# A change to a kernel

A Trainium2 kernel in raw Bass. Each change is traced through the code before it is run; then its result is given, and at the end why.

## The inputs

From the reference program:

~~~python
D_MODEL = 1024
BATCH = 1
SEQ = 512
DEPTH = 2
GRID_W = 64
CTX_LEN = 256
EPS = 1e-6
POOL_WINDOWS = (2, 4, 8, 16)
POOL_GROUPS = len(POOL_WINDOWS)
POOL_GROUP_DIM = D_MODEL // 8
POOL_WIDTH = POOL_GROUPS * POOL_GROUP_DIM
SGU_HEADS = 4
SGU_HEAD_DIM = D_MODEL // 8
SGU_WIDTH = SGU_HEADS * SGU_HEAD_DIM
CHUNK = 128
AB_IN = 2 * POOL_WIDTH + 3 * SGU_WIDTH
AB_MIX = POOL_WIDTH + SGU_WIDTH
FNET_HEADS = 4
FNET_HEAD_DIM = D_MODEL // 8
FNET_WIDTH = FNET_HEADS * FNET_HEAD_DIM
MLA_HEADS = 8
QK_NOPE = 64
QK_ROPE = 32
V_DIM = 64
Q_LORA = D_MODEL // 4
KV_LORA = D_MODEL // 8
MLA_WIDTH = MLA_HEADS * V_DIM
CD_IN = 2 * FNET_WIDTH + Q_LORA + KV_LORA + QK_ROPE + MLA_WIDTH
CD_MIX = FNET_WIDTH + MLA_WIDTH
ROPE_AXIS = QK_ROPE // 2
ROPE_BASE = 10000.0
Q_BLOCK = 128
ALPHA = (2 * DEPTH) ** 0.25
BETA = (8 * DEPTH) ** -0.25
N_EVEN = (DEPTH + 1) // 2
N_ODD = DEPTH // 2
DEPTH_2 = 1
MEM_LEN = 256
NEG_INF = -1e30
CONV_WIDTH = 512
CONV_KERNEL = 31
NSA_HEADS = 8
def setup_inputs(seed=0):
    out = dict(first_inputs(seed))
    for name, value in second_inputs(seed + 1).items():
        if name != "x":
            out[name + "_2"] = value
    return out
def setup_inputs(seed=0):
    import zlib
    import numpy as np
    out = dict(_drawn_inputs(seed))
    spreads = {}
    factors = {'ctx': 8.0,
     'c_ctx': 8.0,
     'ab_b_mod': 8.0,
     'ab_pool_scale': 8.0,
     'ab_sgu_b': 8.0,
     'ab_ln_b': 5.016,
     'cd_b_mod': 8.0,
     'cd_q_norm': 8.0,
     'cd_kv_norm': 8.0,
     'cd_w_q_up': 8.0,
     'cd_w_kv_up': 4.739,
     'cd_ln_b': 4.885,
     'mix_norm_g_2': 6.101,
     'conv_dw_b_2': 3.562,
     'conv_ln_g_2': 6.211,
     'conv_ln_b_2': 7.481,
     'cmp_pos_2': 8.0,
     'cmp_b1_2': 8.0,
     'cmp_b2_2': 8.0,
     'mem_q_norm_g_2': 8.0,
     'mem_kv_norm_g_2': 8.0,
     'peer_norm_g_2': 8.0,
     'peer_w_q_2': 4.14,
     'peer_sub_keys_2': 4.157,
     'peer_u_2': 4.603,
     'peer_v_2': 4.144,
     'final_norm_g_2': 2.823}
    for name, (base, spread) in spreads.items():
        noise = np.random.default_rng([zlib.crc32(name.encode()), seed]).standard_normal(out[name].shape)
        drawn = base * np.exp(spread * noise) if base else spread * noise
        out[name] = __import__('jax').numpy.asarray(drawn.astype(out[name].dtype))
    for name, factor in factors.items():
        out[name] = (out[name] * factor).astype(out[name].dtype)
    return out
~~~

## The kernel

This version passes the check below. Parts that the changes do not touch are left out, as marked.

~~~python
import numpy as np
import concourse.bass as bass
from concourse import mybir
from contextlib import ExitStack
D, L, LC, P = 1024, 512, 256, 128
T = L + LC
KC = D // P
EPS = 1e-6
ALPHA = 4 ** 0.25
NEG = -1e30
SEGS = [(0, L), (L, LC)]
POOL_WINDOWS = (2, 4, 8, 16)
# ... lines 13 to 19 left out
HL = L // 2
# ... lines 21 to 63 left out
class Jobs:
# ... lines 65 to 67 left out
    def take(self, bank):
        self.uses[bank] += 1
        return bank, self.uses[bank]
    def turn(self, n, avoid=()):
        out = []
        for _ in range(n):
            while self.next in avoid:
                self.next = (self.next + 1) % 8
            out.append(self.take(self.next))
# ... lines 77 to 80 left out
def build(nc, a, out):
# ... lines 82 to 88 left out
    with ctx:
# ... lines 90 to 92 left out
        arena = ctx.enter_context(nc.sbuf_tensor("arena", [P, 195 * KB + 64], fp32))
# ... lines 94 to 99 left out
        def area(kb, *shape, dt=None):
            n = int(np.prod(shape))
            v = arena[:, int(kb * KB):int(kb * KB) + n]
            if dt is not None:
                v = v.bitcast(dt)
            if len(shape) == 2:
                v = v.rearrange("p (a b) -> p a b", b=shape[1])
            elif len(shape) == 3:
                v = v.rearrange("p (a b c) -> p a b c", b=shape[1], c=shape[2])
            elif len(shape) == 4:
                v = v.rearrange("p (a b c d) -> p a b c d", b=shape[1], c=shape[2], d=shape[3])
            return v
# ... lines 112 to 123 left out
        X = area(48, KC, T)
        H = area(72, KC, T)
        SQ = H
        A_tok = area(96, 6, 512)
        V_tok = area(108, 6, 512)
        GA = area(120, 4, T)
        GB = area(132, 4, T)
        MIX1 = area(120, 8, T)
        U1 = area(144, 4, T)
# ... lines 133 to 136 left out
        RS1 = area(170, T)
        D1 = area(72, 4, T)
        SUM1 = area(144, T)
        SUM2 = area(96, L)
        MODR_AB = area(144, 2 * D)
        MODR_GATE = area(191, D)
        MODR_CD = area(96, 3 * D)
        KT = area(96, HEADS, T)
        QT = area(120, HEADS, L)
# ... lines 146 to 153 stand in the diff
        MIX2 = area(148, 8, L)
        CQ = area(164, 2, L)
        CKV = area(168, T)
        KR = area(173, T)
        DFTC = area(176, 256)
        WQUP = area(177, 2, 768)
        WKVUP = area(183, D)
        ROPE = area(187, 2, L)
        RTMP = area(191, L)
        NEWTON = ctx.enter_context(nc.sbuf_tensor("newton", [P, 1024], fp32))
        PB = area(80, 2, T)
# ... lines 165 to 171 stand in the diff
        QR = area(104, 4, L)
        KC2 = area(112, 2, 2, L)
        KS = area(120, L)
        KW = area(122, L)
        VSW = area(124, 4, 256)
        CMPW1 = area(128, 2, 16, P)
        UC = area(144, 4, L + TAPS - 1)
        CA = area(153, 4, L)
        CACC = area(161, 4, L)
# ... lines 181 to 204 left out
        MEMT = X[:, :, L:T]
# ... lines 206 to 208 left out
        HM = area(72, 2, KC, HL)
        SQA = area(72, KC, HL)
        RSM2 = area(120, L)
        RSA = area(169, HL)
        MQ = area(96, 2, KC, HL)
        MO = MQ
        MP = area(160, 2, 2, LC)
        MPT = area(164, 2, 2, HL)
        RSM = area(192, LC)
        HA = area(96, KC, HL)
        HB = area(104, KC, HL)
        XB = area(112, KC, HL)
# ... lines 221 to 226 left out
        PQ = area(168, 4, HL)
        S4 = area(172, 4, 256)
        SQB = area(32, 4, HL)
        SUMA = area(168, HL)
        SUMB = area(36, HL)
        VARB = area(37, HL)
        TMPB = area(38, HL)
        RSB = area(39, HL)
# ... lines 235 to 291 left out
        names = """w_used small_loaded inputs_loaded const_ready dve_step cond_ready mod_ab_ready mod_cd_ready
            h1_dve h1_act x_scaled sgu_stats sgu_var sgu_sqrt vn_ready ug_ready ab_const_loaded residual
            centered squared rstd_ready scaled norm_ready h_ready fft_const_loaded mla_const_loaded
# ... lines 295 to 299 left out
        S = {n: sem(n) for n in names}
        row_full = [sem(f"row_full{i}") for i in range(len(ROW_KB))]
        def bank(j, n=512, lo=0, p0=0, p1=P):
            return psum[p0:p1, j[0] * 512 + lo:j[0] * 512 + lo + n]
# ... lines 304 to 308 left out
        def full(eng, j):
            eng.wait_ge(bank_full[j[0]], j[1])
        def freed(ins, j):
            ins.then_inc(bank_free[j[0]], 1)
# ... lines 313 to 318 left out
        J = Jobs()
# ... lines 320 to 332 left out
        j_ln_ab = [mean_ab, J.turn(2)]
# ... lines 334 to 344 left out
        j_dft2 = J.turn(4)
        j_fnet = J.turn(4)
# ... lines 347 to 358 left out
        for i in range(N1):
            j_s1[i] = J.take(2 * (i % 2))
            j_pt1[i] = J.take(4)
            if i % 8 == 0:
                j_o1[i // 8] = J.take(6 + (i // 8) % 2)
# ... lines 364 to 391 left out
        for jj in range(4):
            j_o2[jj] = J.take(6 + jj % 2)
            j_cs[jj] = J.take(5)
            j_cpt[jj] = J.take(5)
        j_ln_cv_var = J.take(5)
        for i in range(64):
            j_s2[i] = J.take(i % 2)
            j_pt2[i] = J.take(3 + i % 2)
        j_mk += [J.take(2) for _ in range(4)]
        j_mv = [J.take(2)]
        j_ln_cv = [[J.take(2)], [j_ln_cv_var]]
        j_mv += [J.take(2)]
        J.align()
        j_rms_mq = J.turn(1)
        j_out2 = J.turn(8, [j_rms_mq[0][0]])
        j_mv += J.turn(2)
        j_mq = [[J.take(6 + c % 2) for c in range(8)]]
        j_mq.append([J.take(6 + c % 2) for c in range(4)])
        j_s3 = [[J.take(h % 2) for h in range(4)]]
        j_pt3 = [[J.take(2 + h % 2) for h in range(4)]]
        j_o3 = [[J.take(4 + h % 2) for h in range(4)]]
# ... lines 413 to 423 stand in the diff
        for hp in range(2, HEADS2):
            j_pq.append(J.take(4))
            j_sc.append(J.take(4))
        j_s3.append([J.take(5) for _ in range(4)])
        j_pt3.append([J.take(6) for _ in range(4)])
        j_o3.append([J.take(7) for _ in range(4)])
        j_mo.append([J.take(5 + c % 2) for c in range(8)])
        j_rms_pe.append(J.take(7))
        j_tx.append([J.take(k) for k in (5, 6, 5, 6)])
        j_th.append([J.take(k) for k in (7, 5, 6, 7)])
# ... lines 434 to 439 left out
        def _(sp):
# ... lines 441 to 443 left out
            def load(b, slot):
                sp.dma_start(slots[slot].rearrange("p a k m -> p (a k m)"), a["weights"][b, :, :])\
                  .then_inc(w_full[slot], 16)
# ... lines 447 to 451 left out
            for b in range(N_RING):
# ... lines 453 to 458 left out
                load(b, BLOCK_SLOT[b])
# ... lines 460 to 472 left out
        def _(pe):
# ... lines 474 to 529 left out
            for half in range(2):
                w = weights("ab_in", half)
                for t in range(6):
# ... lines 533 to 536 left out
                    for k in range(KC):
                        if (half, t) == (0, 0):
                            pe.wait_ge(S["h1_dve"], k + 1)
                        ins = mm(bank(j), H[:, k, t * P:(t + 1) * P], w[:, :, k, :], start=(k == 0), stop=(k == KC - 1))
                    done(ins, j)
                release_block(j)
            for b in range(3):
                w = weights("ab_in", 2 + b)
                for c in range(4):
                    for s, (lo, n) in enumerate(SEGS):
                        feat(j_ab_feat[8 * b + 2 * c + s], w[:, c, :, :], H, lo, n)
# ... lines 548 to 582 left out
            chunk_sum(j_ln_ab[0][0], SUM1[:, 0:L], L, 15)
            chunk_sum(j_ln_ab[0][1], SUM1[:, L:T], LC, 16)
            modulation_rows("cd_mod_hi", j_mod_cd_rows[3:6], range(0, 3))
            norm_sum(j_ln_ab[1][0], SQ, 0, L, KC, S["squared"], 0)
            modulation_columns(j_mod_cd_rows, j_mod_cd[0], MODR_CD)
            norm_sum(j_ln_ab[1][1], SQ, L, LC, KC, S["squared"], KC)
            w = weights("cd_in", 0)
            for c in range(2):
                feat(j_cq[c], w[:, c, :, :], H, 0, L, ready=0 if c == 0 else None)
            for s, (lo, n) in enumerate(SEGS):
                if s == 1:
                    pe.wait_ge(S["h_ready"], 16)
                feat(j_ckv[s], w[:, 2, :, :], H, lo, n)
                feat(j_kr[s], w[:, 3, :, :], H, lo, n, m=32)
            release_block(j_kr[1])
            for b, jobs in ((1, j_fin), (2, j_fg), (3, j_dg)):
                w = weights("cd_in", b)
                for c in range(4):
                    feat(jobs[c], w[:, c, :, :], H, 0, L)
# ... lines 602 to 608 left out
            for s, (lo, n) in enumerate(SEGS):
                claim(pe, j_lora[1 + s])
                done(mm(bank(j_lora[1 + s], n), ones[:, :], LSQ[:, lo:lo + n], start=True, stop=True), j_lora[1 + s])
            pe.wait_ge(S["fft_const_loaded"], 48)
            read_out(pe, j_fin)
            for t in range(4):
                for hp in range(2):
                    j = j_dft1[2 * t + hp]
                    claim(pe, j)
                    for q in range(2):
                        ins = mm(bank(j, 256, 256 * q), F_IN[:, 2 * hp + q, t * P:(t + 1) * P], DFTC[:, :],
                                 start=True, stop=True)
                    done(ins, j)
            read_out(pe, j_dft1)
            for h in range(4):
# ... lines 624 to 637 stand in the diff
            claim(pe, j_krr[0])
            done(mm(bank(j_krr[0], L, p1=32), RROT[0:32, 0:32], KR[0:32, 0:L], start=True, stop=True), j_krr[0])
            pe.wait_ge(S["lora_ready"], 4)
            def rotary_partner(h):
                read_out(pe, [j_qup[h]])
                claim(pe, j_qrr[h])
                done(mm(bank(j_qrr[h], p0=64, p1=96), RROT[64:96, 0:32], QT[64:96, h, :], start=True, stop=True), j_qrr[h])
            for h in range(8):
                claim(pe, j_qup[h])
                for k in range(2):
# ... lines 648 to 661 left out
            def scores1(i):
# ... lines 663 to 669 left out
                done(mm(bank(j, 256, 512), QT[0:QK, h, qt * P:(qt + 1) * P], KT[0:QK, h, 512:T], start=True, stop=True), j)
# ... lines 671 to 705 left out
            read_out(pe, j_fnet + j_o1)
# ... lines 707 to 735 left out
            for b, jobs in ((0, j_ca), (1, j_cb), (2, j_q2), (3, j_k2)):
                w = weights("in2", b)
                for c in range(4):
                    feat(jobs[c], w[:, c, :, :], H, 0, L, ready=16 if (b, c) == (0, 0) else None)
                release_block(jobs[3])
            w = weights("in2", 4)
            for t in range(4):
                if t == 2:
                    read_out(pe, j_q2 + j_k2)
                    for c in range(4):
                        claim(pe, j_qr2[c])
                        done(mm(bank(j_qr2[c]), RMAT[:, :], QN[:, c, :], start=True, stop=True), j_qr2[c])
                    for c, src in enumerate((KS, KW)):
                        claim(pe, j_kr2[c])
                        done(mm(bank(j_kr2[c]), RMAT[:, :], src[:, :], start=True, stop=True), j_kr2[c])
# ... lines 751 to 757 stand in the diff
                j = j_hid[kv]
                claim(pe, j)
                for lp in range(16):
                    src = KC2[:, kv, :, 2 * lp:2 * lp + 16 * (N_CMP - 1) + 1:16]
                    ins = mm(bank(j, 2 * N_CMP), CMPW1[:, kv, lp, :], src, start=(lp == 0), stop=(lp == 15))
                done(ins, j)
            read_out(pe, j_hid)
            claim(pe, j_kct[0])
            for g in range(2):
# ... lines 767 to 899 left out
            def memory_queries(s, c):
                w = weights("mem_q", c // 4)
                j = j_mq[s][c]
                claim(pe, j)
                for k in range(KC):
                    if c == 0:
                        pe.wait_ge(S["h_ready"], 24 + 8 * s + k + 1)
                    ins = mm(bank(j, HL), w[:, c % 4, k, :], HM[:, s, k, :], start=(k == 0), stop=(k == KC - 1))
                done(ins, j)
                if s == 1 and c % 4 == 3:
                    release_block(j)
            def scores3(s, h):
                j = j_s3[s][h]
                claim(pe, j)
                read_out(pe, j_mq[s][2 * h:2 * h + 2])
# ... lines 915 to 919 left out
            def transpose3(s, h):
# ... lines 921 to 923 left out
                for kt in range(2):
                    for qt in range(2):
                        ins = nc.tensor.transpose(bank(j, P, kt * HL + qt * P), MP[:, h % 2, qt, kt * P:(kt + 1) * P], ident[:, :])
                done(ins, j)
            def values3(s, h):
# ... lines 929 to 931 left out
                for c in range(2):
                    for kt in range(2):
                        ins = mm(bank(j, HL, HL * c), MV[:, kt, h * 256 + c * P:h * 256 + (c + 1) * P], MPT[:, h % 2, kt, :],
                                 start=(kt == 0), stop=(kt == 1))
                done(ins, j)
            for c in range(5):
                memory_queries(0, c)
            scores3(0, 0)
            memory_queries(0, 5)
            scores3(0, 1)
            memory_queries(0, 6)
            transpose3(0, 0)
            memory_queries(0, 7)
            transpose3(0, 1)
            values3(0, 0)
            memory_queries(1, 0)
            scores3(0, 2)
            memory_queries(1, 1)
# ... lines 950 to 952 left out
            memory_queries(1, 2)
            transpose3(0, 3)
            values3(0, 2)
            memory_queries(1, 3)
            values3(0, 3)
            def mem_o_step(s, first, last):
                for n in range(first, last):
# ... lines 960 to 962 left out
                    if k == 0:
                        claim(pe, j)
                    if c == 0 and k % 2 == 0:
                        read_out(pe, [j_o3[s][k // 2]])
                    ins = mm(bank(j, HL), w[:, c % 4, k, :], MO[:, s, k, :], start=(k == 0), stop=(k == KC - 1))
                    if k == KC - 1:
                        done(ins, j)
                        if s == 1 and c % 4 == 3:
                            pe.wait_ge(bank_full[j[0]], j[1])
# ... lines 972 to 977 stand in the diff
                    ins = nc.tensor.transpose(bank(job, P, m * P), src[:, m0 + m, t * P:(t + 1) * P], ident[:, :])
                done(ins, job)
            def query_steps(hp, first, last):
                s, m = hp // 8, hp // 2
                pe.wait_ge(S["pq_full"], 16 * (m + 1))
                j = j_pq[hp]
                for n in range(first, last):
                    p, k = divmod(n, KC)
                    if n == 0:
# ... lines 987 to 989 left out
                    ins = mm(bank(j, HL, HL * p), PQW[:, 2 * (hp % 2) + p, k, :], (HA, HB)[s][:, k, :], start=(k == 0), stop=(k == KC - 1))
# ... lines 991 to 1025 left out
            def second_half(b):
# ... lines 1027 to 1036 left out
                if b == e + 4:
                    chunk_sum(j_rms_pe[1], SUMB[:, :], HL, 48)
# ... lines 1039 to 1063 left out
                done(ins, j)
            first_queries(0, 0)
            first_queries(0, 1)
            first_queries(1, 0)
            pe.wait_ge(S["subk_loaded"], 16)
            first_scores(0)
            first_queries(1, 1)
            token_major(j_tx[0][0], X, 0, 0)
            first_scores(1)
            for m in range(1, 4):
# ... lines 1074 to 1080 stand in the diff
            for n in range(ITEMS):
                for q, b in enumerate(ITEM_BATCHES[n]):
                    weighted_rows(b)
                    if n % 2 == 0 and n // 2 + 2 < HEADS2:
                        query_steps(n // 2 + 2, 2 * q, 2 * q + 2)
                    if n % 2 == 1 and q == 2 and n // 2 + 2 < HEADS2:
                        key_scores(n // 2 + 2)
                    second_half(b)
        @block.scalar
        def _(act):
            fn = nc.scalar.activation
            def copy_out(j, dst, n=512, func=ACT.Copy, p0=0, p1=P, free=True, lo=0):
                full(act, j)
                ins = fn(dst, bank(j, n, lo, p0, p1), func)
                if free:
                    freed(ins, j)
# ... lines 1097 to 1107 left out
            for k in range(KC):
                fn(H[:, k, L:T], X[:, k, L:T], ACT.Identity, bias=mod_ab[:, k, 1:2], scale=mod_ab[:, 8 + k, 1:2])\
# ... lines 1110 to 1144 left out
            root(j_ln_ab[1][0], RS1[:, 0:L], L)
            act.wait_ge(S["mod_cd_ready"], 1)
            def modulated(s, lo, n):
                for k in range(KC):
                    act.wait_ge(S["scaled"], KC * s + k + 1)
                    fn(H[:, k, lo:lo + n], X[:, k, lo:lo + n], ACT.Identity, bias=fold_b[:, k, s:s + 1],
                       scale=fold_g[:, k, s:s + 1]).then_inc(S["h_ready"], 1)
            modulated(0, 0, L)
            root(j_ln_ab[1][1], RS1[:, L:T], LC)
# ... lines 1154 to 1162 left out
            fn(LSQ[:, :], CKV[:, :], ACT.Square).then_inc(S["lora_sq"], 1)
# ... lines 1164 to 1167 left out
                copy_out(j_fin[c], F_IN[:, c, :])
            for jobs, dst in ((j_fg, FG), (j_dg, DG)):
                for c in range(4):
                    copy_out(jobs[c], dst[:, c, :], func=ACT.Silu)
            root(j_rms_mem[0], RSM[:, :], LC)
            root(j_lora[0], RSQ[:, :], L)
            root(j_lora[1], RSKV[:, 0:L], L)
            root(j_lora[2], RSKV[:, L:T], LC)
            for n in range(8):
# ... lines 1177 to 1183 stand in the diff
            for hp in range(4):
                for s, (lo, n) in enumerate(SEGS):
                    copy_out(j_kup[2 * hp + s], KT[0:64, 2 * hp, lo:lo + n], n, p1=64, free=False)
                    copy_out(j_kup[2 * hp + s], KT[0:64, 2 * hp + 1, lo:lo + n], n, p0=64, p1=P)
            for t in range(6):
                copy_out(j_vup[t], VT[:, t, :])
            def soft_exp(i, buf, n, scale, j):
                act.wait_ge(S["p_max"], i + 1)
                ins = fn(buf, bank(j, n), ACT.Exp, bias=nmx[:, i % 8:i % 8 + 1], scale=scale,
                         accum_out=rsum[:, i % 8:i % 8 + 1])
                freed(ins, j)
# ... lines 1195 to 1201 left out
            for i in range(N1 + 1):
                if i < N1:
                    after(i, j_pt1)
                    soft_exp(i, PB[:, i % 2, :], T, QK ** -0.5, j_s1[i])
                if i >= 1:
                    pt_out(0, i - 1, j_pt1[i - 1], PTB[(i - 1) % 4][:, :], T, ring=4)
# ... lines 1208 to 1238 left out
            for kv in range(2):
                read_out(act, [j_pos[kv]])
                full(act, j_hid[kv])
                freed(fn(HD[:, kv, 0:2 * N_CMP], bank(j_hid[kv], 2 * N_CMP), ACT.Gelu_apprx_tanh,
# ... lines 1243 to 1245 left out
            freed(fn(KCT[:, 0:N_CMP], bank(j_kct[0], N_CMP), ACT.Identity, bias=vc("cmp_b2")), j_kct[0])
# ... lines 1247 to 1302 left out
            def memory_queries_out(s, c):
                copy_out(j_mq[s][c], MQ[:, s, c, :], HL)
            def exp3(s, h):
# ... lines 1306 to 1311 left out
                freed(ins, j)
            def transposed3(s, h):
                copy_out(j_pt3[s][h], MPT[:, h % 2, :, :].rearrange("p a b -> p (a b)"))
            def values_out(s, h):
                j = j_o3[s][h]
                full(act, j)
                freed(fn(MO[:, s, 2 * h:2 * h + 2, :], bank(j).rearrange("p (a b) -> p a b", a=2), ACT.Copy), j)
            for c in range(5):
                memory_queries_out(0, c)
            exp3(0, 0)
            memory_queries_out(0, 5)
            exp3(0, 1)
            memory_queries_out(0, 6)
            transposed3(0, 0)
            memory_queries_out(0, 7)
            transposed3(0, 1)
            values_out(0, 0)
            memory_queries_out(1, 0)
            exp3(0, 2)
            memory_queries_out(1, 1)
            exp3(0, 3)
            transposed3(0, 2)
            values_out(0, 1)
            memory_queries_out(1, 2)
            transposed3(0, 3)
            values_out(0, 2)
            memory_queries_out(1, 3)
            values_out(0, 3)
            for k in range(KC):
# ... lines 1341 to 1346 stand in the diff
                if hp >= 2:
                    act.wait_ge(S["select_step"], (2 * (hp - 2) + 1) * SELECT_STEPS + 1)
                copy_out(j_sc[hp], S4[:, 2 * (hp % 2):2 * (hp % 2) + 2, :].rearrange("p a b -> p (a b)"))
            def topk_exp(n):
                act.wait_ge(S["topk_max"], n + 1)
                fn(gexp[:, :], best[:, :], ACT.Exp, bias=nbest[:, :], accum_out=gsum[:, :]).then_inc(S["topk_exp"], 1)
            def activate(b):
                rows_ = BATCHES[b]
                act.wait_ge(S["u_dotted"], rows_[-1] + 1)
                x = DOTS[:, rows_[0]:rows_[-1] + 1]
# ... lines 1357 to 1395 left out
            def first_query_out(t):
                full(act, j_pq0[t])
                freed(fn(PQ[:, 0:2, t * P:(t + 1) * P], bank(j_pq0[t], 2 * P).rearrange("p (a b) -> p a b", a=2), ACT.Copy), j_pq0[t])
            first_query_out(0)
            copy_out(j_sc0[0], S4[:, 0, :], 256)
            first_query_out(1)
            copy_out(j_tx[0][0], HTT[0][:, 0:512])
            copy_out(j_sc0[1], S4[:, 1, :], 256)
            for m in range(1, 4):
                copy_out(j_tx[0][m], HTT[m // 2][:, 512 * (m % 2):512 * (m % 2) + 512])
# ... lines 1406 to 1412 stand in the diff
            query_out(1)
            scores_out(1)
            for n in range(ITEMS):
                for q, b in enumerate(ITEM_BATCHES[n]):
                    if (n, q) == (20, 0):
                        for t in range(2):
                            square(t)
                        roots(0, 2)
                    activate(b)
                    if n + 2 < ITEMS and q == 5:
# ... lines 1423 to 1448 left out
        def _(dve):
# ... lines 1450 to 1465 left out
            def modulation_sums(job, bias, dst, first, n):
# ... lines 1467 to 1469 left out
                freed(ins, job)
# ... lines 1471 to 1478 left out
            for k in range(KC):
                v.tensor_scalar(H[:, k, 0:L], X[:, k, 0:L], mod_ab[:, 8 + k, 0:1], mod_ab[:, k, 0:1], ALU.mult, ALU.add)\
# ... lines 1481 to 1498 left out
            for c in range(4):
                for s, (lo, n) in enumerate(SEGS):
                    j = j_ab_feat[8 + 2 * c + s]
                    full(dve, j)
                    freed(v.tensor_copy(U1[:, c, lo:lo + n], bank(j, n)), j)
            for i in range(8):
# ... lines 1505 to 1508 left out
                freed(v.tensor_copy(D1[:, g, lo:lo + n], bank(j, n)), j)
            read_out(dve, j_ab_feat[0:8])
            for i in range(8):
# ... lines 1512 to 1515 left out
                freed(v.scalar_tensor_tensor(out=GA[:, g, lo:lo + n], in0=bank(j, n), scalar=vc("pool_scale", g),
# ... lines 1517 to 1524 left out
            for i in range(8):
# ... lines 1526 to 1530 left out
                freed(v.tensor_tensor(GB[:, h, lo:lo + n], bank(j, n), GB[:, h, lo:lo + n], ALU.mult), j)
# ... lines 1532 to 1545 left out
            for c in range(8):
                for s, (lo, n) in enumerate(SEGS):
                    j = j_ab_out[2 * c + s]
                    full(dve, j)
                    freed(v.scalar_tensor_tensor(out=X[:, c, lo:lo + n], in0=bank(j, n), scalar=mod_ab[:, 16 + c, s:s + 1],
# ... lines 1551 to 1554 left out
            def center(j, buf, lo, n, kc, size):
# ... lines 1556 to 1562 left out
                freed(v.tensor_copy(spare_col[:, :], bank(j, 1)), j)
            def variance(j, size, n):
                full(dve, j)
                freed(v.tensor_scalar(NEWTON[:, 0:n], bank(j, n), 1.0 / size, EPS, ALU.mult, ALU.add), j)
# ... lines 1567 to 1586 left out
            for s, (lo, n) in enumerate(SEGS):
                center(j_ln_ab[0][s], X, lo, n, KC, D)
            variance(j_ln_ab[1][0], D, L)
# ... lines 1590 to 1601 left out
            variance(j_ln_ab[1][1], D, LC)
            inverse(RS1[:, L:T], LC)
            scale(RS1[:, L:T], X, L, LC, KC)
# ... lines 1605 to 1612 left out
            invert(j_lora[0], RSQ[:, :], 256)
            invert(j_lora[1], RSKV[:, 0:L], P)
            invert(j_lora[2], RSKV[:, L:T], P, LC)
            for c in range(2):
                v.scalar_tensor_tensor(out=CQ[:, c, :], in0=CQ[:, c, :], scalar=vc("q_norm", c), in1=RSQ[:, :],
                                       op0=ALU.mult, op1=ALU.mult).then_inc(S["lora_ready"], 1)
            for lo, n in SEGS:
                v.scalar_tensor_tensor(out=CKV[:, lo:lo + n], in0=CKV[:, lo:lo + n], scalar=vc("kv_norm"),
                                       in1=RSKV[:, lo:lo + n], op0=ALU.mult, op1=ALU.mult).then_inc(S["lora_ready"], 1)
            read_out(dve, j_fg + j_dg)
# ... lines 1623 to 1629 stand in the diff
            link(v.tensor_tensor(RTMP[0:32, :], bank(j, p1=32), ROPE[0:32, 1, :], ALU.mult))
            link(v.tensor_tensor(KR[0:32, 0:L], KR[0:32, 0:L], ROPE[0:32, 0, :], ALU.mult))
            freed(v.tensor_tensor(KR[0:32, 0:L], KR[0:32, 0:L], RTMP[0:32, :], ALU.add), j)
            read_out(dve, [j])
            for h in range(8):
                j = j_qrr[h]
                full(dve, j)
                link(v.tensor_tensor(RTMP[64:96, :], bank(j, p0=64, p1=96), ROPE[64:96, 1, :], ALU.mult))
                link(v.tensor_tensor(QT[64:96, h, :], QT[64:96, h, :], ROPE[64:96, 0, :], ALU.mult))
                freed(v.tensor_tensor(QT[64:96, h, :], QT[64:96, h, :], RTMP[64:96, :], ALU.add), j)
                read_out(dve, [j])
            def row_max(i, j, n, scale):
                c = i % 8
                full(dve, j)
                link(v.reduce_max(mx[:, c:c + 1], bank(j, n), axis=AX))
# ... lines 1645 to 1654 left out
            row_max(0, j_s1[0], T, QK ** -0.5)
            row_max(1, j_s1[1], T, QK ** -0.5)
            for i in range(N1):
                normalise(i, j_s1[i], PB[:, i % 2, :])
                if i + 2 < N1:
                    row_max(i + 2, j_s1[i + 2], T, QK ** -0.5)
                if i % 8 == 3 and i > 3:
                    j = j_o1[i // 8 - 1]
                    full(dve, j)
                    freed(v.tensor_tensor(DG[:, i // 8 - 1, :], bank(j), DG[:, i // 8 - 1, :], ALU.mult), j)
            j = j_o1[3]
            full(dve, j)
            freed(v.tensor_tensor(DG[:, 3, :], bank(j), DG[:, 3, :], ALU.mult), j)
# ... lines 1668 to 1687 left out
            for c in range(8):
                j = j_cd_out[c]
                full(dve, j)
                freed(v.scalar_tensor_tensor(out=X[:, c, 0:L], in0=bank(j), scalar=mod_cd[:, 16 + c, 0:1],
# ... lines 1692 to 1704 left out
            rms_apply(RS2[:, :], "mix_g", X, H, L)
            for kv in range(2):
                j = j_pos[kv]
                full(dve, j)
                freed(v.tensor_tensor(cmp_bias[:, kv:kv + 1], bank(j, 1), vc("cmp_b1", kv), ALU.add), j)
# ... lines 1710 to 1733 left out
            for n_, j in enumerate(j_qr2 + j_kr2):
# ... lines 1735 to 1740 left out
                freed(v.tensor_tensor(dst, dst, tmp, ALU.add), j)
                read_out(dve, [j])
            def cmp_shift(jj):
# ... lines 1744 to 1750 left out
                freed(v.tensor_tensor(pc[:, 4:8, :], s3[:, 4:8, :], CMASK[:, :, 0:N_CMP], ALU.add), j)
                read_out(dve, [j])
                link(v.reduce_max(cmx[:, :], pc, axis=AX))
                v.tensor_tensor(pc, pc, cmx[:, :].rearrange("p (t o) -> p t o", o=1).to_broadcast([P, 8, N_CMP]),
                                ALU.subtract).then_inc(S["cmp_shifted"], 1)
            def cmp_normalise(jj):
                dve.wait_ge(S["cmp_exp"], jj + 1)
                link(v.reduce_sum(csum[:, :], PC[:, :, 0:N_CMP], axis=AX))
# ... lines 1759 to 1769 left out
            def masked_max(p):
                for i in (2 * p, 2 * p + 1):
                    c, n, j = i % 8, (ITEMS2[i][1] + 1) * P, j_s2[i]
                    full(dve, j)
                    freed(v.tensor_tensor_reduce(out=SM[:, i % 4, 0:n], in0=bank(j, n), in1=MASK[:, L - n:L], scale=1.0,
# ... lines 1775 to 1795 left out
            for p in range(32):
# ... lines 1797 to 1805 left out
                if p % 8 == 1 and p > 1:
                    j = j_o2[p // 8 - 1]
                    full(dve, j)
                    freed(v.tensor_copy(OATT[:, p // 8 - 1, :], bank(j)), j)
# ... lines 1810 to 1820 left out
            freed(v.tensor_copy(OATT[:, 3, :], bank(j)), j)
            for c in range(8):
                j = j_out2[c]
                full(dve, j)
                freed(v.tensor_tensor(X[:, c, 0:L], bank(j), X[:, c, 0:L], ALU.add), j)
# ... lines 1826 to 1828 left out
            for s in range(2):
                for k in range(KC):
                    v.scalar_tensor_tensor(out=HM[:, s, k, :], in0=X[:, k, HL * s:HL * s + HL], scalar=vc("memq_g", k),
                                           in1=RSM2[:, HL * s:HL * s + HL], op0=ALU.mult, op1=ALU.mult).then_inc(S["h_ready"], 1)
            counts["h"] += 2 * KC
            def row_max3(s, h):
# ... lines 1835 to 1837 left out
                link(v.reduce_max(mx[:, c:c + 2], bank(j).rearrange("p (a b) -> p a b", a=2), axis=AX))
# ... lines 1839 to 1849 left out
            for c in range(8):
                j = j_mo[0][c]
                full(dve, j)
                freed(v.tensor_tensor(X[:, c, 0:HL], bank(j, HL), X[:, c, 0:HL], ALU.add), j)
                dve.wait_ge(S["squared"], 44 + c + 1)
                add_chunk(SUMA[:, :], SQA[:, c, :], c == 0)
            invert(j_rms_pe[0], RSA[:, :], D, HL)
            rms_apply(RSA[:, :], "peer_g", X, HA, HL)
            def second_half(b):
# ... lines 1859 to 1863 left out
                for c in range(8):
                    j = j_mo[1][c]
                    if b == MEM_O_END[c] + 2:
# ... lines 1867 to 1869 left out
                        freed(v.tensor_tensor(XB[:, c, :], bank(j, HL), XB[:, c, :], ALU.add), j)
# ... lines 1871 to 1875 left out
                if b == e + 6:
                    full(dve, j)
                    freed(v.tensor_scalar(VARB[:, :], bank(j, HL), 1.0 / D, EPS, ALU.mult, ALU.add), j)
# ... lines 1879 to 1919 left out
            def experts(n):
                for p, pf in enumerate((paf, pbf)):
                    chained(v.tensor_tensor(EQ[:, :, :], along_j(pf[:, :]), along_k(vc("iota16", 0, 16)), ALU.is_equal), n)
                    chained(v.tensor_tensor(EQ[:, :, :], EQ[:, :, :], along_k(tidf[:, p * 16:(p + 1) * 16]), ALU.mult), n)
                    chained(v.reduce_sum(exf[:, p * 16:(p + 1) * 16], EQ[:, :, :], axis=AX), n)
# ... lines 1925 to 1948 left out
            def add_y(t):
                for q in range(2):
                    full(dve, j_y[t][q])
                freed(v.tensor_tensor(HTT[t][:, 0:512], HTT[t][:, 0:512], bank(j_y[t][0]), ALU.add), j_y[t][0])
                freed(v.tensor_tensor(HTT[t][:, 512:D], HTT[t][:, 512:D], bank(j_y[t][1]), ALU.add), j_y[t][1])
# ... lines 1954 to 2003 left out
        def _(pool):
            g = nc.gpsimd
            def load(dst, name, ready):
                pool.dma_start(dst, a[name]).then_inc(S[ready], 16)
            def flat2(x):
                return x.rearrange("p a b -> p (a b)")
            def flat3(x):
                return x.rearrange("p a b c -> p (a b c)")
            pool.wait_ge(S["h1_dve"], KC)
            load(flat3(POOLM[:, :, :, :]), "pool_band", "ab_const_loaded")
            load(flat2(POOLW[:, :, :]), "pool_w", "ab_const_loaded")
            load(flat2(SGUW[:, :, :]), "sgu_w", "ab_const_loaded")
            load(flat2(SGUB[:, :, :]), "sgu_b", "ab_const_loaded")
            load(flat2(WQUP[:, :, :]), "w_q_up", "mla_const_loaded")
            load(WKVUP[:, :], "w_kv_up", "mla_const_loaded")
            load(flat2(ROPE[:, :, :]), "rope", "mla_const_loaded")
            load(RROT[:, :], "rope_swap", "mla_const_loaded")
            load(DFTC[:, :], "dft_c", "fft_const_loaded")
            for c in range(4):
                read_out(pool, j_ab_feat[8 + 2 * c:10 + 2 * c] + j_ab_feat[16 + 2 * c:18 + 2 * c])
                g.tensor_tensor(GB[:, c, :], U1[:, c, :], GB[:, c, :], ALU.mult).then_inc(S["ug_ready"], 1)
                pool.wait_ge(S["ug_ready"], c + 1)
                pool.wait_ge(S["ab_const_loaded"], 64)
                g.tensor_tensor(U1[:, c, :].rearrange("p (t i) -> p t i", i=P), GB[:, c, :].rearrange("p (t i) -> p t i", i=P),
                                SGUB[:, c, :].rearrange("p (o i) -> p o i", o=1).to_broadcast([P, 6, P]), ALU.mult)\
                    .then_inc(S["ug_biased"], 1)
# ... lines 2030 to 2036 stand in the diff
            full(pool, j_dft2[3])
            for h in range(8):
                g.tensor_copy(KT[64:96, h, :], KR[0:32, :]).then_inc(S["k_rope_ready"], 1)
            full(pool, j_o1[3])
            load(POSI[:, :], "positions", "pos_loaded")
            for dst, name in ((flat3(CMPW1[:, :, :, :]), "cmp_w1"), (flat2(CMASK[:, :, :]), "cmp_mask"),
                              (RMAT[:, :], "nsa_swap"), (flat2(CMPW2[:, :, :]), "cmp_w2"), (flat2(CPOS[:, :, :]), "cmp_pos")):
                load(dst, name, "nsa_const_loaded")
            full(pool, j_cd_out[7])
# ... lines 2046 to 2051 left out
            load(MASK[:, :], "mask", "mask_loaded")
            full(pool, j_mq[0][3])
            load(flat2(SUBK[:, :, :]), "sub_keys", "subk_loaded")
            read_out(pool, j_out2)
            for c in range(KC):
                g.tensor_copy(XB[:, c, :], X[:, c, HL:L]).then_inc(S["xb_ready"], 1)
            pool.wait_ge(S["xb_ready"], KC)
            read_out(pool, j_tx[0])
            for i in range(N_ROWS):
# ... lines 2061 to 2078 left out
                g.indirect_dma_start(out=ROW[ROW_PLACE[i]][:, :], out_offset=None, in_=a["peer_uv"],
                                     in_offset=bass.IndirectOffsetOnAxis(ap=IDX[:, n, e:e + 1], axis=0))\
                 .then_inc(row_full[ROW_PLACE[i]], 16)
def chunks(w):
    n = w.shape[1] // 512
    return w.reshape(KC, P, n, 4, P).transpose(2, 1, 3, 0, 4).reshape(n, P, 4 * KC * P)
def columns(v):
    return v.reshape(-1, P).T
def pad(w, n):
    return np.concatenate([w, np.zeros((w.shape[0], n - w.shape[1]), w.dtype)], axis=1)
def constants():
    f = np.float32
    t = np.arange(L)
    band = np.zeros((P, 4, 5, P), f)
    for g, w in enumerate(POOL_WINDOWS):
        lo, hi = np.clip(t - w // 2, 0, L), np.clip(t + w - w // 2, 0, L)
        m = ((t[None, :] >= lo[:, None]) & (t[None, :] < hi[:, None])) / (hi - lo)[:, None] - np.eye(L)
        for i, (o, s) in enumerate(((0, 0), (1, 1), (3, 3), (1, 0), (0, 1))):
            band[:, g, i, :] = m[o * P:(o + 1) * P, s * P:(s + 1) * P].T
# ... lines 2098 to 2104 stand in the diff
    for base in (0, 64):
        for i in range(32):
            angle = ((t // 64) if i < 16 else (t % 64)).astype(f) * inv[i % 8]
            rope[base + i, 0], rope[base + i, 1] = np.cos(angle), np.sin(angle)
            first = i % 16 < 8
            swap[base + (i + 8 if first else i - 8), i] = -1.0 if first else 1.0
    nsa_swap = np.zeros((P, P), f)
    inv_freq = np.zeros((P, 1), f)
    for g in range(2):
        for i in range(16):
# ... lines 2115 to 2117 left out
    q = np.arange(P)
    mask = np.concatenate([np.zeros((P, L - P)), np.where(q[None, :] <= q[:, None], 0.0, NEG)], axis=1)
    ends = np.arange(32) * 16 + 31
    cmp_mask = np.where(ends[None, None, :] <= (q[:, None] + P * np.arange(4)[None, :])[:, :, None], 0.0, NEG)
    return {"pool_band": band.reshape(P, -1), "dft_c": dft_c.astype(f), "dft_l": dft_l.reshape(P, -1).astype(f),
            "rope": rope.reshape(P, -1), "rope_swap": swap, "nsa_swap": nsa_swap, "inv_freq": inv_freq,
            "mask": mask.astype(f), "cmp_mask": cmp_mask.reshape(P, -1).astype(f),
            "cmp_valid": (q >= 31).astype(f)[:, None], "iota16": np.tile(np.arange(16, dtype=f), (P, 1)),
            "ident": np.eye(P, dtype=f)}
def kernel(**inputs):
    import concourse.bacc as bacc
    from concourse.bass_utils import run_bass_kernel_spmd
    i = {k: np.asarray(x) for k, x in inputs.items()}
    c = constants()
    heads = [4 * g + j for j in range(4) for g in range(2)]
    ab = i["ab_w_in"][0]
    cd = i["cd_w_in"][0]
    w2 = i["w_in_2"][0]
# ... lines 2136 to 2141 stand in the diff
        i["ab_w_mod"][0][:, 2 * D:3 * D],
        i["cd_w_mod"][0][:, 0:3 * 512],
        i["ab_w_out"][0],
        i["cd_w_mod"][0][:, 3 * 512:3 * D],
# ... lines 2146 to 2157 stand in the diff
        return w.reshape(n, P, -1).transpose(1, 0, 2).reshape(P, -1)
    vecs = {
        "cond": np.stack([i["c"][0].reshape(KC, P), i["c_ctx"].reshape(KC, P)], axis=2).transpose(1, 0, 2).reshape(P, 16),
        "ab_b_mod": columns(i["ab_b_mod"][0]), "cd_b_mod": columns(i["cd_b_mod"][0]),
        "pool_scale": columns(i["ab_pool_scale"][0]), "ab_ln_g": columns(i["ab_ln_g"][0]), "ab_ln_b": columns(i["ab_ln_b"][0]),
        "cd_ln_g": columns(i["cd_ln_g"][0]), "cd_ln_b": columns(i["cd_ln_b"][0]), "q_norm": columns(i["cd_q_norm"][0]),
        "kv_norm": columns(i["cd_kv_norm"][0]), "mix_g": columns(i["mix_norm_g_2"][0]),
        "memq_g": columns(i["mem_q_norm_g_2"][0]), "memkv_g": columns(i["mem_kv_norm_g_2"][0]),
        "peer_g": columns(i["peer_norm_g_2"][0]),
        "conv_w": i["conv_dw_w_2"][0].reshape(TAPS, 4, P).transpose(2, 1, 0).reshape(P, 4 * TAPS),
        "conv_b": columns(i["conv_dw_b_2"][0]), "conv_ln_g": columns(i["conv_ln_g_2"][0]),
        "conv_ln_b": columns(i["conv_ln_b_2"][0]), "cmp_b1": i["cmp_b1_2"][0].T,
        "cmp_b2": np.concatenate([i["cmp_b2_2"][0, 0], i["cmp_b2_2"][0, 0]])[:, None],
        "inv_freq": c.pop("inv_freq"), "cmp_valid": c.pop("cmp_valid"), "iota16": c.pop("iota16"),
    }
    arrays = {
        "weights": np.concatenate([chunks(m) for m in mats], axis=0),
        "vec": np.concatenate([vecs[n] for n, _ in VEC_SIZES], axis=1),
        "rows": i["cmp_b2_2"][0, 1][None, :],
        "sgu_b": np.broadcast_to(i["ab_sgu_b"][0].reshape(1, -1), (P, 4 * P)),
        "xin": tok.reshape(T, KC, P).transpose(2, 1, 0).reshape(P, KC * T),
        "mem": i["mem_2"][0].reshape(LC, KC, P).transpose(2, 1, 0).reshape(P, KC * LC),
        "pool_w": i["ab_pool_w"][0].transpose(1, 0, 2).reshape(P, -1),
# ... lines 2181 to 2187 stand in the diff
        "positions": np.broadcast_to(i["positions_2"][0:1], (P, L)),
        "sub_keys": i["peer_sub_keys_2"][0].reshape(16, P, P).transpose(2, 0, 1).reshape(P, -1),
        "final_g": np.broadcast_to(i["final_norm_g_2"][None, :], (P, D)),
        "peer_uv": np.concatenate([i["peer_u_2"][0], i["peer_v_2"][0]], axis=1),
        **c,
    }
    nc = bacc.Bacc("TRN2", target_bir_lowering=False, num_devices=1)
    feeds, aps = {}, {}
    for name, x in arrays.items():
        x = np.ascontiguousarray(x)
        feeds[f"in_{name}"] = x
        aps[name] = nc.dram_tensor(f"in_{name}", x.shape, mybir.dt.from_np(x.dtype), kind="ExternalInput").ap()
# ... lines 2200 to 2202 left out
    return got.reshape(1, L, D)
~~~

## The check

Each version is built for the chip and then run in the instruction-level simulator with its race detector on. The run must end, and the outputs must be finite and agree with the reference within bounds. A version can fail by a data race, a semaphore race, a deadlock, NaN or inf, wrong values, a read of memory that it has not written, or a refusal by the build. The simulator fills memory that was never written with NaN and refuses most reads of bytes that still belong to an earlier tile. The race detector takes semaphore waits and drains, with what follows from them, as order. Queue order serves between TensorE's matmuls and transposes, except in the row-tile case below; on another engine it does not order a compute instruction's write after an earlier compute instruction's read, whatever the distance. It also counts as data races, when nothing orders them, two engines on one PSUM bank and 32-partition quadrant, reads included; two matmuls from different row tiles of one tiling mode into one bank and quadrant; and two Pool instructions in which different Q7 cores both read or both write the same 16 partitions, the cores being counted from each operand's start partition. A wait on an engine's compute instruction covers its earlier compute instructions. Most reads of SBUF or PSUM bytes last written under another tensor's name are refused, padding included.

## Change 1, to the kernel above

~~~diff
--- before.py
+++ after.py
@@ -146,8 +146,8 @@
         VT = area(136, 6, 512)
         F_IN = area(96, 4, L)
         FAB = area(104, 4, 4, 256)
-        DFTL = area(120, 2, 4, L)
-        FNETW = area(136, 4, 512)
+        DFTL = area(120, 2, 4, HL + 1)
+        FNETW = area(128.25, 2, 4, 512)
         SPEC = area(72, 4, L)
         FG = area(148, 4, L)
         DG = area(156, 4, L)
@@ -165,7 +165,7 @@
         PTB = [area(kb, T) for kb in (86, 89, 92, 164)]
         RSQ = area(92, L)
         RSKV = area(80, T)
-        LSQ = area(144, T)
+        LSQ = area(145, T)
         CQSQ = [area(171, L), area(193, L)]
         RROT = area(195, 32)
         QN = area(96, 4, L)
@@ -413,11 +413,12 @@
         J.align()
         j_rms_pe = J.turn(1)
         j_mo = [J.turn(8, [j_rms_pe[0][0]])]
+        j_mq[1] += [J.take(5)]
         j_pq0 = [J.take(4), J.take(6)]
         j_sc0 = [J.take(1), J.take(2)]
         j_tx = [[J.take(k) for k in (0, 3, 5, 7)]]
         j_th = [[J.take(k) for k in (4, 6, 0, 3)]]
-        j_mq[1] += [J.take(k) for k in (5, 7, 5, 7)]
+        j_mq[1] += [J.take(k) for k in (7, 5, 7)]
         j_pq = [None, J.take(4)]
         j_sc = [None, J.take(2)]
         j_y = [[J.take(2 * (t % 2)), J.take(2 * (t % 2) + 1)] for t in range(4)]
@@ -624,14 +625,17 @@
                 claim(pe, j_dft2[h])
                 for t in range(4):
                     for q in range(2):
-                        ins = mm(bank(j_dft2[h]), FAB[:, t, h, q * P:(q + 1) * P], DFTL[:, q, t, :],
+                        ins = mm(bank(j_dft2[h], HL + 1), FAB[:, t, h, q * P:(q + 1) * P], DFTL[:, q, t, :],
                                  start=(t == 0 and q == 0), stop=(t == 3 and q == 1))
                 done(ins, j_dft2[h])
             read_out(pe, j_dft2)
             for m in range(4):
                 claim(pe, j_fnet[m])
                 for k in range(4):
-                    ins = mm(bank(j_fnet[m]), FNETW[:, k, m * P:(m + 1) * P], SPEC[:, k, :], start=(k == 0), stop=(k == 3))
+                    mm(bank(j_fnet[m], HL + 1), FNETW[:, 0, k, m * P:(m + 1) * P], SPEC[:, k, 0:HL + 1], start=(k == 0), stop=(k == 3))
+                for k in range(4):
+                    ins = mm(bank(j_fnet[m], HL - 1, HL + 1), FNETW[:, 1, k, m * P:(m + 1) * P], SPEC[:, k, 1:HL],
+                             start=(k == 0), stop=(k == 3))
                 done(ins, j_fnet[m])
             read_out(pe, j_kr)
             pe.wait_ge(S["mla_const_loaded"], 48)
@@ -751,7 +755,7 @@
                 j = j_v2[t]
                 claim(pe, j)
                 for k in range(KC):
-                    ins = mm(bank(j, 384), H[:, k, t * P:(t + 1) * P], w[:, 0:3, k, :], start=(k == 0), stop=(k == KC - 1))
+                    ins = mm(bank(j, 280), H[:, k, t * P:(t + 1) * P], w[:, :, k, 0:70], start=(k == 0), stop=(k == KC - 1))
                 done(ins, j)
             release_block(j)
             for kv in range(2):
@@ -972,6 +976,7 @@
                             pe.sem_inc(S["mem_o_used"], 1)
             mem_o_step(0, 0, 8 * KC)
             chunk_sum(j_rms_pe[0], SUMA[:, :], HL, 40)
+            memory_queries(1, 4)
             def token_major(job, src, m0, t):
                 claim(pe, job)
                 for m in range(4):
@@ -1074,7 +1079,7 @@
                 token_major(j_tx[0][m], X, 4 * (m % 2), m // 2)
             for m in range(4):
                 token_major(j_th[0][m], HA, 4 * (m % 2), m // 2)
-            for c in range(4, 8):
+            for c in range(5, 8):
                 memory_queries(1, c)
             query_steps(1, 0, 2 * KC)
             key_scores(1)
@@ -1177,7 +1182,7 @@
                 t, hp = divmod(n, 2)
                 copy_out(j_dft1[n], FAB[:, t, 2 * hp:2 * hp + 2, :].rearrange("p a b -> p (a b)"))
             for h in range(4):
-                copy_out(j_dft2[h], SPEC[:, h, :])
+                copy_out(j_dft2[h], SPEC[:, h, 0:HL + 1], HL + 1)
             full(act, j_fnet[3])
             for h in range(8):
                 copy_out(j_qup[h], QT[0:QK, h, :], p1=QK)
@@ -1341,6 +1346,7 @@
                 read_out(act, [j_mo[0][k]])
                 fn(SQA[:, k, :], X[:, k, 0:HL], ACT.Square).then_inc(S["squared"], 1)
             root(j_rms_pe[0], RSA[:, :], HL)
+            memory_queries_out(1, 4)
             def query_out(hp):
                 copy_out(j_pq[hp], PQ[:, 2 * (hp % 2):2 * (hp % 2) + 2, :].rearrange("p a b -> p (a b)"))
             def scores_out(hp):
@@ -1406,7 +1412,7 @@
             for m in range(4):
                 copy_out(j_th[0][m], HNT[m // 2][:, 512 * (m % 2):512 * (m % 2) + 512])
             topk_exp(0)
-            for c in range(4, 7):
+            for c in range(5, 7):
                 memory_queries_out(1, c)
             topk_exp(1)
             memory_queries_out(1, 7)
@@ -1623,7 +1629,8 @@
             for m in range(4):
                 j = j_fnet[m]
                 full(dve, j)
-                freed(v.tensor_tensor(FG[:, m, :], bank(j), FG[:, m, :], ALU.mult), j)
+                v.tensor_tensor(FG[:, m, 0:HL + 1], bank(j, HL + 1), FG[:, m, 0:HL + 1], ALU.mult)
+                freed(v.tensor_tensor(FG[:, m, HL + 1:L], bank(j, HL - 1, HL + 1)[:, ::-1], FG[:, m, HL + 1:L], ALU.mult), j)
             dve.wait_ge(S["mla_const_loaded"], 48)
             j = j_krr[0]
             full(dve, j)
@@ -2030,7 +2037,9 @@
             full(pool, j_ab_out[14])
             full(pool, j_ab_out[15])
             load(flat3(DFTL[:, :, :, :]), "dft_l", "fft_const_loaded")
-            load(flat2(FNETW[:, :, :]), "fnet_w", "fft_const_loaded")
+            for s in range(2):
+                full(pool, j_ln_ab[0][s])
+            load(flat3(FNETW[:, :, :, :]), "fnet_w", "fft_const_loaded")
             pool.wait_ge(S["h_ready"], 16)
             pool.dma_start(MEMT, a["mem"].rearrange("p (k m) -> p k m", k=KC)).then_inc(S["mem_loaded"], 16)
             read_out(pool, j_krr + j_kr)
@@ -2098,7 +2107,7 @@
     ac = 2 * np.pi * (np.outer(np.arange(P), np.arange(P)) % P) / P
     al = 2 * np.pi * (np.outer(t, t) % L) / L
     dft_c = np.concatenate([np.cos(ac), -np.sin(ac)], axis=1) / np.sqrt(L * P)
-    dft_l = np.stack([np.cos(al), np.sin(al)]).reshape(2, 4, P, L).transpose(2, 0, 1, 3)
+    dft_l = np.stack([np.cos(al), np.sin(al)])[:, :, 0:HL + 1].reshape(2, 4, P, HL + 1).transpose(2, 0, 1, 3)
     inv = (np.float32(10000.0) ** (-np.arange(0, 16, 2, dtype=f) / 16)).astype(f)
     rope = np.zeros((P, 2, L), f)
     swap = np.zeros((P, 32), f)
@@ -2136,6 +2145,7 @@
     out2 = i["w_out_2"][0]
     q2 = np.concatenate([w2[:, 1024 + 64 * h:1088 + 64 * h] for h in heads], axis=1)
     kv2 = [w2[:, 1536 + P * n:1664 + P * n] for n in range(6)]
+    v2 = np.concatenate([kv2[3], kv2[5], w2[:, 2304:2328]], axis=1)
     mats = [
         i["ab_w_mod"][0][:, 0:2 * D],
         np.concatenate([ab[:, 0:512], ab[:, 1536:2048], ab[:, 512:1024], ab[:, 1024:1536], ab[:, 2048:2560]], axis=1),
@@ -2146,12 +2156,13 @@
         np.concatenate([pad(cd[:, 1024:1440], 512), cd[:, 0:512], cd[:, 512:1024], cd[:, 1440:1952]], axis=1),
         i["cd_w_out"][0], i["w_mem_k_2"][0][:, 0:512],
         np.concatenate([w2[:, 0:1024], q2, kv2[0], kv2[1], kv2[2], kv2[4],
-                        pad(np.concatenate([kv2[3], kv2[5], w2[:, 2304:2328]], axis=1), 512)], axis=1),
+                        *[pad(v2[:, 70 * n:70 * n + 70], P) for n in range(4)]], axis=1),
         i["w_mem_k_2"][0][:, 512:D], i["w_mem_v_2"][0][:, 0:512],
         np.concatenate([out2[0:512]] + [out2[512 + 64 * h:576 + 64 * h] for h in heads], axis=0),
         i["w_mem_v_2"][0][:, 512:D], i["w_mem_q_2"][0], i["w_mem_o_2"][0], i["peer_w_q_2"][0],
     ]
     kvup = i["cd_w_kv_up"][0].reshape(P, HEADS, 2, 64)
+    fnet, mirrored = i["cd_fnet_w"][0], (P - np.arange(P)) % P
     x, cx = i["x"][0], i["ctx"][0]
     tok = np.concatenate([x, cx], axis=0)
     def rows_of(w, n):
@@ -2181,7 +2192,7 @@
         "sgu_w": i["ab_sgu_w"][0].transpose(2, 0, 1).reshape(P, -1),
         "w_q_up": rows_of(i["cd_w_q_up"][0], 2),
         "w_kv_up": kvup.transpose(0, 2, 1, 3).reshape(P, D),
-        "fnet_w": rows_of(i["cd_fnet_w"][0], 4),
+        "fnet_w": np.concatenate([rows_of(w, 4) for w in (fnet, fnet.reshape(4, P, -1)[:, mirrored].reshape(fnet.shape))], axis=1),
         "cmp_w1": i["cmp_w1_2"][0].reshape(2, 16, P, P).transpose(2, 0, 1, 3).reshape(P, -1),
         "cmp_w2": i["cmp_w2_2"][0].transpose(1, 0, 2).reshape(P, -1),
         "cmp_pos": i["cmp_pos_2"][0].reshape(2, 16, P).transpose(2, 0, 1).reshape(P, -1),
~~~

### Trace

1. Diff, in order.
 - Areas: DFTL becomes [P,2,4,257] at 120. FNETW becomes [P,2,4,512] at 128.25. LSQ moves from 144 to 145.
 - Jobs: j_mq[1][4] takes bank 5 earlier; the remaining three take 7, 5, 7.
 - PE Fourier part: dft2 writes 257 columns; fnet runs two groups per bank (257 and 255 columns).
 - PE in2 block 4: 280 columns from w[:, :, k, 0:70].
 - PE: memory_queries(1, 4) moves up behind chunk_sum(j_rms_pe[0]); the later loop starts at 5.
 - ACT: SPEC copy of 257 columns; memory_queries_out(1, 4) moves behind root(j_rms_pe[0]).
 - DVE: FG product in two parts, the second reversed.
 - Pool: two full waits before the fnet_w load.
 - Host: dft_l cut to 257 columns, v2 in four padded pieces of 70, fnet_w with a mirrored copy.

2. Areas, with RROT = area(195, 32) inside 195*KB+64, and KB is 256 fp32. DFTL starts at 30720 and holds 2056 elements, ending at 32776. FNETW starts at 32832 and holds 4096, ending at 36928, which is 144.25. LSQ starts at 37120 and ends at 37888, which is 148, where FG begins. No live pair among these overlaps.

3. Does FNETW land on bytes still in use? 128.25 to 144 lies in MIX1 (120..144), and Pool already waits on j_ab_out[14] and [15] being full. 144 to 144.25 is new and lies in SUM1[:, 0:64] and U1. SUM1 is read by `chunk_sum(j_ln_ab[0][0], SUM1[:, 0:L], ...)`. Pool now executes `full(pool, j_ln_ab[0][s])` for both segments before this load, so that read is complete, and the DVE writes to SUM1 precede that read. U1 belongs to the mixing stage before the output projection. Closed by the added wait.

4. What overwrites FNETW later? QT (120..136) now overlaps it. ACT has `full(act, j_fnet[3])` before `copy_out(j_qup[h], QT...)`, and that increment comes after every FNETW read. VT (136..148) is written behind full of j_vup, issued after fnet on PE, whose matmuls complete in order. CMPW1 loads behind j_o1[3]. Closed.

5. LSQ gains 147..148. The printed names there are U1, MODR_AB, VT and UC. The first two are finished before ACT squares CKV, and the PE reads of LSQ precede the vup matmuls that gate VT. UC comes later still. The names in the omitted area lines cannot be checked.

6. Can the new Pool waits hang? PE does these two chunk sums before the j_ln_ab[1] sums and before any H of the cd stage. Pool next waits for h_ready 16, which follows them anyway. The DFTC and DFTL loads precede the new waits. fft_const_loaded receives 3 loads of 16, total 48, as PE waits. No cycle and no changed count.

7. Fourier algebra. SPEC[d,l] is the real part of a 2D DFT of real input, so SPEC[d, 512-l] = SPEC[(128-d)%128, l]. For output l = 257..511, sum W[d]SPEC[d,l] = sum W[mirror d]SPEC[d,512-l]. The host mirrors rows inside each 128-row head: d=0 stays 0, d=1 becomes 127. The second group reads SPEC columns 1..255 (255 of them) into bank columns 257..511. Element i holds the column for l = 511-i. Reversed, position r has i = 254-r, giving l = 257+r, and it multiplies FG[:, m, 257+r]. First r=0: l'=255, l=257. Last r=254: l'=1, l=511. Columns 0 and 256 are computed directly, so all 512 are covered.

8. Two groups in one bank: does the second start harm the first? The first group ends at k=3 before the second begins. The Trainium skill's PSUM page says `first_mm` clears the bank's bits, not its data, and nothing accumulates further onto columns 0..256. Each group is safe.

9. Host shapes. dft_l is (2,512,257), reshaped to (2,4,128,257) and transposed to [128,2,4,257], matching flat3 with 2056 elements. fnet_w is two [P,2048] parts, 4096 wide, slot s then k then column, matching FNETW[:, s, k, ...]. Reshape(4,P,-1) of the 512x512 weight groups rows by head, as F_IN and SPEC do.

10. SPEC initialisation: ACT writes 0:257 for each h; PE waits read_out(j_dft2) and reads 0:257 and 1:256. No unwritten column is read. PE then signals only on the second group's last matmul, which covers the first group as well.

11. DVE: the first multiply has no increment, the second carries freed. Their FG ranges 0:257 and 257:512 are disjoint, neither reads the other's output, and the later signal covers the earlier instruction. Is `[:, ::-1]` legal? The operand is one PSUM input with step -1 in the free dimension; the skill's VectorE page names step ±1 as an ordinary pattern and 1x for any stride. The slice itself depends on the builder accepting a negative step, which no printed line contradicts. It remains a small risk.

12. in2 block 4. v2 is 128+128+24 = 280 columns = 4 x 70. Four pads to 128 give 512, so the whole matrix is 1024+512+512+512 = 2560, still five blocks. chunks places piece n at w[:, n, k, :], so w[:, :, k, 0:70] runs over the 280 in order: n=0 gives 0..69, n=3 gives 210..279. The destination bank(j,280) matches. The consumers of j_v2 are left out; real columns end at 280, and only a read of padding would differ.

13. memory_queries(1,4). Bank 5 takes: its j_mo[0] use, then mq(1,4), then j_tx[0][2], then mq(1,6). PE issue order is the same: mem_o, chunk_sum, mq4, tx, mq6. Bank 7: tx[0][3], mq5, mq7, matching the loop 5, 6, 7. claim waits for DVE to free the mo job before it. ACT frees mq4 right after the root and ahead of copy_out of j_tx[0][0], so the claim of tx[0][2] is met. List order in j_mq[1] stays indices 0..7, so scores3(1,h) waits on the right jobs.

14. Data for that move: HM[:, 1] is 80..88, and its h_ready was waited at (1,0). SQA is 72..80, so its squares do not touch HM[:, 1]. MQ[:, 1, 4] is 108..109, while PE's MO[:, 0] and DVE's HA occupy 96..104. The earlier QR use of 108..109 ended before out2. mem_q block 1 is released only at (1,7), which remains last. No hazard and no early release.

15. ACT/DVE coupling: ACT finishes root before waiting on mq4, so DVE's invert can proceed to RSA and HA without it. PE issues mq4 right after the sum and needs nothing from HA. No wait circle.

16. Weighing: the riskiest new access is the fnet_w load into 144..144.25, closed by the two full waits on j_ln_ab[0]. Residual doubt lies in the reversed AP and in the unprinted j_v2 readers. The forecast is a pass.

Verdict before the run: it passes the check (chance of passing: 86 in 100).

### Result

The version passed the check. It also gave the right result on a Trainium2 chip.

## Why change 1 passed

A near version failed with a data race:

~~~text
RaceCondition: Single-core race (core 0)
WRITE(arena) without proper synchronization with prior op READ(arena) which is PE instruction #673, but this WRITE is only synchronized with PE instructions through #672. The current op is SDMA packets on SWDGE queue 0 (qPoolDynamic) engines 0,1,2,3,4,5,6,7,8,9,10,11,12,13,14,15 (#10 on engine 0).
Prior Instruction I-1006 :  PE Matmult wait:S[chunks_summed]>=15 out=[dt.float32@psum_set+3584:[[4096, 128], [1, 512]]] in=[dt.float32@arena_set+36864:[[49984, 128], [1, 512]], dt.float32@ones_set:[[128, 128], [1, 128]]] start_tensor_calc=True stop_tensor_calc=True tile_size=(128, 128) tile_position=(0, 0)  update:S[bank_full7]++1
[cut]
~~~

From that version to this one:

~~~diff
--- before.py
+++ after.py
@@ -2038,4 +2038,6 @@
             full(pool, j_ab_out[15])
             load(flat3(DFTL[:, :, :, :]), "dft_l", "fft_const_loaded")
+            for s in range(2):
+                full(pool, j_ln_ab[0][s])
             load(flat3(FNETW[:, :, :, :]), "fnet_w", "fft_const_loaded")
             pool.wait_ge(S["h_ready"], 16)
~~~

The widened table is where this change could most easily break. `FNETW = area(128.25, 2, 4, 512)` covers elements 32832 to 36928 of the arena row, and `SUM1` starts at 144*256 = 36864, so the last 64 elements of the table lie on `SUM1[:, 0:64]`. PE reads those in `chunk_sum(j_ln_ab[0][0], SUM1[:, 0:L], L, 15)`.

The near version lacked `full(pool, j_ln_ab[0][s])`. Its message names a PE Matmult that waits for `S[chunks_summed]>=15` and reads `arena_set+36864` with 512 columns, which is that call. The unordered write is an SDMA write from the Pool queue, synchronized with PE only through #672, one instruction short of #673. The message does not name the DMA; likely it is the `fnet_w` load, the one that the two added lines precede.

In this version the waits stand before the load. The matmul that reads `SUM1` carries the `bank_full7` increment, so the `s = 0` wait orders the read before the write. The check's rule, that semaphore waits count as order, decides the case. The `s = 1` read starts at element 37376, past the table's end, so it does not overlap.

The trace in hindsight. The forecast was right. Step 3 decided it: it placed 144 to 144.25 on `SUM1[:, 0:64]` and closed the read by the two new waits, and the near version's message shows that same read. Recounting the areas, the 257 and 255 columns, the mirrored index, the 2560 weight columns and the takes of banks 5 and 7 changes nothing. 

The result settles the doubts left open: the reversed operand of step 11 is accepted by the build and gives right values on the chip, and the readers of `j_v2` left out in step 12 agree with 280 packed columns. Step 5 rested partly on area lines left out, and the pass shows no fault there.

To carry over. When a preloaded constant table is enlarged or moved in a shared arena, compute its new end in elements, list each buffer that the added bytes overlap, and check that the load waits for the last read of each one used before it.
